# A change to a kernel

A Trainium2 kernel in Tile for eight cores. Each change is traced through the code before it is run; then its result is given, and at the end why.

## The inputs

From the reference program:

~~~python
D_MODEL = 1024
BATCH = 1
SEQ = 1024
DEPTH = 1
CHUNK = 64
Q_BLOCK = 128
HEAD_DIM = 64
A_HEADS = 4
A_VDIM = 2 * HEAD_DIM
B_HEADS = 8
B_LEFT_CHUNKS = 8
B_BAND = (B_LEFT_CHUNKS + 1) * CHUNK
B_REL_CLIP = 128
C_HEADS = 8
T5_BUCKETS = 32
T5_MAX_DIST = 2048
N_BRANCH = 3
A_QK_W = A_HEADS * 2 * HEAD_DIM
A_V_W = A_HEADS * A_VDIM
B_W = B_HEADS * HEAD_DIM
C_W = C_HEADS * HEAD_DIM
IN_WIDTH = 2 * A_QK_W + A_V_W + 3 * B_W + 3 * C_W + C_HEADS + N_BRANCH * D_MODEL
D_FF = -(-8 * D_MODEL // (3 * 256)) * 256
RMS_EPS = 1e-6
NEG_INF = -1e30
kernel_name = "hybrid_gated_diff_band_forget_block"
_drawn_inputs = setup_float32
def setup_float32(seed: int = 0) -> dict:
    key = jax.random.key(0)
    ks = jax.random.split(key, 20)
    f32 = jnp.float32
    nrm = lambda k, shape, s: jax.random.normal(k, shape, f32) * s
    return {
        "x": nrm(ks[0], (BATCH, SEQ, D_MODEL), 1.0),
        "norm_mix_g": 1.0 + nrm(ks[1], (DEPTH, D_MODEL), 0.05),
        "w_in": nrm(ks[2], (DEPTH, D_MODEL, IN_WIDTH), D_MODEL ** -0.5),
        "b_forget": jax.random.uniform(ks[3], (DEPTH, C_HEADS), f32, 2.0, 6.0),
        "diff_lambda": nrm(ks[4], (DEPTH, 4, HEAD_DIM), 0.1),
        "diff_subln_g": 1.0 + nrm(ks[5], (DEPTH, A_VDIM), 0.05),
        "t5_table": nrm(ks[6], (T5_BUCKETS, A_HEADS), 0.5),
        "b_rel_table": nrm(ks[7], (DEPTH, B_REL_CLIP + CHUNK, B_HEADS), 0.5),
        "w_br_a": nrm(ks[8], (DEPTH, A_V_W, D_MODEL), A_V_W ** -0.5),
        "w_br_b": nrm(ks[9], (DEPTH, B_W, D_MODEL), B_W ** -0.5),
        "w_br_c": nrm(ks[10], (DEPTH, C_W, D_MODEL), C_W ** -0.5),
        "w_out": nrm(ks[11], (DEPTH, D_MODEL, D_MODEL), D_MODEL ** -0.5),
        "norm_ffn_g": 1.0 + nrm(ks[12], (DEPTH, D_MODEL), 0.05),
        "w_gate_up": nrm(ks[13], (DEPTH, D_MODEL, 2 * D_FF), D_MODEL ** -0.5),
        "w_down": nrm(ks[14], (DEPTH, D_FF, D_MODEL), D_FF ** -0.5),
        "final_norm_g": 1.0 + nrm(ks[15], (D_MODEL,), 0.05),
    }
def setup_float32(seed=0):
    import zlib
    import numpy as np
    out = dict(_drawn_inputs(seed))
    spreads = {}
    factors = {'diff_lambda': 50.801}
    for name, (base, spread) in spreads.items():
        noise = np.random.default_rng([zlib.crc32(name.encode()), seed]).standard_normal(out[name].shape)
        drawn = base * np.exp(spread * noise) if base else spread * noise
        out[name] = __import__('jax').numpy.asarray(drawn.astype(out[name].dtype))
    for name, factor in factors.items():
        out[name] = (out[name] * factor).astype(out[name].dtype)
    return out
def setup_inputs():
    return {k: jnp.asarray(v).astype(jnp.bfloat16) for k, v in setup_float32(0).items()}
~~~

## The kernel

This version passes the check below. Lines that stand in the diff are not repeated here, as marked.

~~~python
import numpy as np
import ml_dtypes
import concourse.bass as bass
import concourse.tile as tile
from concourse import mybir
from concourse.kernels.custom_comms.operand import get_peer_info
from concourse.libnrt import PhysicalAddress, logical_to_physical_core_id
F32 = mybir.dt.float32
BF = mybir.dt.bfloat16
ACT = mybir.ActivationFunctionType
OP = mybir.AluOpType
P = 128
S = 1024
D = 1024
DC = 8
NT = 8
DFF = 2816
BIG = 1e30
EPS = 1e-6
ALL8 = ("core_a", "core_b", "hbm")
GROUPS = [list(range(8))]
RING = 13
def input_shard_spec():
    return {
# ... lines 25 to 31 stand in the diff
    base = arm.logical - rank
    pas = [
        PhysicalAddress.from_phys(
            logical_to_physical_core_id(base + r, arm.node_id_4, trn_type="TRN2"), node_id=arm.node_id_4
        )
        for r in range(8)
    ]
    return rank, [None] + [get_peer_info(pas[r], pas[0]) for r in range(1, 8)]
def t5_onehot():
    nb = 16
    max_exact = 8
    rel = np.arange(1152) - 1023
    n = np.abs(rel)
    nf = np.maximum(n, 1).astype(np.float32)
    large = max_exact + (
        np.log(nf / np.float32(max_exact)) / np.float32(np.log(2048 / max_exact)) * np.float32(nb - max_exact)
    ).astype(np.int32)
    large = np.minimum(large, nb - 1)
    bucket = np.where(rel > 0, nb, 0) + np.where(n < max_exact, n, large)
    oh = np.zeros((32, 1152), np.float32)
    oh[bucket, np.arange(1152)] = 1.0
    return oh.astype(ml_dtypes.bfloat16)
def kernel(tc, ins, outs):
    nc = tc.nc
    out = outs[0]
    pe, dve, act, pool, sp_ = nc.tensor, nc.vector, nc.scalar, nc.gpsimd, nc.sync
    w_in = ins["w_in"][:, :, :].rearrange("o (k p) c -> p (o k) c", p=P)
    pid_sp = nc.sync.partition_id()
    ident_np = np.eye(P, dtype=np.float32)
    cb = np.zeros((P, 3 * P), np.float32)
    cb[:, 0:P] = ident_np
    cb[:, P:2 * P] = ident_np[::-1]
    cb[:, 2 * P:][np.arange(P)[:, None] < np.arange(P)[None, :]] = BIG
    tri_np = np.triu(np.ones((P, P), np.float32)).view(ml_dtypes.bfloat16)
    cb_d = nc.inline_tensor(np.concatenate([cb.astype(ml_dtypes.bfloat16), tri_np], axis=1), name="cb_c")
    oh_d = nc.inline_tensor(t5_onehot(), name="t5oh_c")
    vrow_d = nc.dram_tensor("vrow", [1, 2048], BF)
    from contextlib import ExitStack
    with ExitStack() as es:
        const = es.enter_context(tc.sbuf_pool(name="const", bufs=1))
        ring = es.enter_context(tc.sbuf_pool(name="ring", bufs=RING))
        ps = es.enter_context(tc.psum_pool(name="ps", bufs=1))
        work = es.enter_context(tc.sbuf_pool(name="work", bufs=2))
        fes = es.enter_context(ExitStack())
        front = fes.enter_context(tc.sbuf_pool(name="front", bufs=1))
        ees = es.enter_context(ExitStack())
        early = ees.enter_context(tc.sbuf_pool(name="early", bufs=1, side="right"))
# ... lines 79 to 101 stand in the diff
        kA = front.tile([P, S], BF, name="kA")
        qB = front.tile([P, S], BF, name="qB")
        qC = front.tile([P, S], BF, name="qC")
        dve.memset(qA[64:128, :], 0.0)
# ... lines 106 to 128 stand in the diff
        wtiles = {}
        wdmas = []
        def sync_after(a, b):
            tc.add_manual_dep(a.ins, b.ins.name,
                              mybir.DependencyInfo(mybir.DependencyClass.Sync, mybir.DependencyReason.DATA),
                              reason="order of transfers")
        def wload(key, shape, src, lag=2):
            t = ring.tile([P, 4096], BF, name=f"w_{key}", tag="w")
            v = t[:, 0:shape[0] * shape[1]].rearrange("p (a b) -> p a b", a=shape[0])
            ins_ = nc.sync.dma_start(out=v, in_=src)
            if not wdmas:
                sync_after(ins_, cc.last_trigger)
            if len(wdmas) >= lag:
                sync_after(ins_, wdmas[-lag])
            wdmas.append(ins_)
            wtiles[key] = v
# ... lines 145 to 151 stand in the diff
            return [nc.sync.dma_start(out=dst, in_=w_in[:, :, bass.ds(col, n)], allow_slow_non_contiguous=True)
                    for dst, col, n in items]
        slices((wa[:, :, 0:64], p64, 64), (wa[:, :, 64:128], 512 + p64, 64),
# ... lines 155 to 172 stand in the diff
            for n in ("a", "c", "b"):
                wload(f"br{n}", (4, 1024), ins["w_br_" + n][:, :, :].rearrange("o (k p) c -> p (o k) c", p=P))
            wo_d = ins["w_out"][:, :, :].rearrange("o (k p) c -> p (o k) c", p=P)
            for h in range(2):
                wload(f"out{h}", (8, 512), wo_d[:, :, h * 512:(h + 1) * 512])
            gu_d = ins["w_gate_up"][:, :, :].rearrange("o (k p) c -> p (o k) c", p=P)
            for j in range(6):
                n = 512 if j < 5 else 256
                wload(f"gt{j}", (8, n), gu_d[:, :, j * 512:j * 512 + n])
                wload(f"up{j}", (8, n), gu_d[:, :, DFF + j * 512:DFF + j * 512 + n])
            wd_d = ins["w_down"][:, :, :].rearrange("o (k p) c -> p (o k) c", p=P)
# ... lines 184 to 225 stand in the diff
            if flip[0]:
                if scale is None:
                    act.copy(dst, src)
                else:
                    act.activation(dst, src, ACT.Identity, scale=scale)
            else:
                if scale is None:
                    dve.tensor_copy(dst, src)
                else:
                    dve.tensor_scalar(dst, src, scale, None, OP.mult)
        va = work.tile([P, 1024], BF, name="va", tag="pb", bufs=3)
        vb = work.tile([P, 1024], BF, name="vb", tag="pb", bufs=3)
        vps = psS("vps")
        vps2 = psG("vps2")
        for n0 in (0, 512):
            pe.matmul(vps[0:1, n0:n0 + 512], t5c[:], oh[:, n0:n0 + 512], start=True, stop=True)
        pe.matmul(vps2[0:1, 0:128], t5c[:], oh[:, 1024:1152], start=True, stop=True)
        act.activation(va[0:1, :], vps[0:1, :], ACT.Copy, scale=-1.0)
        act.activation(vb[0:1, 0:128], vps2[0:1, 0:128], ACT.Copy, scale=-1.0)
        vbb = vb[0:1, 128:896]
        with tc.issue_after(hsc.ins):
            dve.tensor_scalar(vbb[:, 0:511], brow[0:1, 0:1].to_broadcast([1, 511]), -1.0, None, OP.mult)
            dve.tensor_scalar(vbb[:, 511:703], brow[0:1, :], -1.0, None, OP.mult)
            dve.tensor_scalar(vbb[:, 703:768], brow[0:1, 191:192].to_broadcast([1, 65]), -1.0, None, OP.mult)
        nc.sync.dma_start(out=vrow_d[:, 0:1024], in_=va[0:1, :])
        nc.sync.dma_start(out=vrow_d[:, 1024:1920], in_=vb[0:1, 0:896])
        TA = const.tile([P, 1024], BF, name="TA")
        TB = const.tile([P, 640], BF, name="TB")
        vflat = vrow_d[:, :]
        H1 = work.tile([P, 1024], BF, name="H1", tag="pt", bufs=3)
        H2 = work.tile([P, 1024], BF, name="H2", tag="pt", bufs=3)
        nc.sync.dma_start(out=H1[:], in_=bass.AP(vflat.tensor, 0, [[1, P], [1, 1024]]))
        nc.sync.dma_start(out=H2[:, 0:640], in_=bass.AP(vflat.tensor, 1152, [[1, P], [1, 640]]))
        load_rest()
        kBC = front.tile([P, S], BF, name="kBC")
        vv = front.tile([P, NT, 256], BF, name="vv")
        gT = const.tile([P, 3, 8, P], BF, name="gT")
        def gate(b, h):
            pg = psG("pg")
            wt = wtiles[f"g{b}{h}"]
            for c in range(4):
                for k in range(DC):
                    pe.matmul(pg[:, c * P:(c + 1) * P], wt[:, k, c * P:(c + 1) * P], ho[:, k, :],
                              start=(k == 0), stop=(k == DC - 1))
            act.activation(gT[:, b, h * 4:(h + 1) * 4, :], pg[:].rearrange("p (a b) -> p a b", a=4), ACT.Tanh, scale=0.5)
        def sevac(dst, src, scale, eng):
            if eng == 0:
                act.activation(dst, src, ACT.Copy, scale=scale)
# ... lines 274 to 289 stand in the diff
        act.activation(qB[0:64, :], pq[0:64, :], ACT.Copy, scale=-0.125)
# ... lines 291 to 300 stand in the diff
        dve.tensor_copy(TA[:], hps[:])
        hps2 = psS("hps2")
        pe.matmul(hps2[:, 0:512], flipi, H2[:, 0:512], start=True, stop=True)
        pe.matmul(hps2[:, 512:640], flipi, H2[:, 512:640], start=True, stop=True)
        act.copy(TB[:], hps2[:, 0:640])
        pool.memset(TA[0:64, 960:1024], BIG)
        pool.memset(TB[0:64, 576:640], BIG)
        pool.memset(TB[64:128, 0:64], BIG)
# ... lines 309 to 334 stand in the diff
        jobs = [0]
        def attend(br, i):
            lo = max(0, i - 4) if br == "b" else 0
            nb = i + 1 - lo
            w = nb * P
            k0 = lo * P
            q, kk = {"a": (qA, kA), "b": (qB, kBC), "c": (qC, kBC)}[br]
            sp = psS("sp")
            for c in range(0, w, 512):
                n = min(512, w - c)
                last = c + n == w
                pe.matmul(sp[:, c:c + n], q[:, i * P:(i + 1) * P], kk[:, k0 + c:k0 + c + n],
                          start=True, stop=not (last and br == "c"))
                if last and br == "c":
                    pe.matmul(sp[:, w - P:w], ident, cmask, start=False, stop=True)
            if br == "a":
                t = TA[:, 1024 - w:1024]
            elif br == "b":
                t = TB[:, 640 - w:640]
            else:
                t = cbc[:, 0:w]
            sb = work.tile([P, 1024], F32, name="sb", tag="sb", bufs=2)
            mn = work.tile([P, 1], F32, name="mn", tag="mn", bufs=4)
            dve.tensor_tensor_reduce(sb[:, 0:w], t, sp[:, 0:w], 1.0, 3.0e38, OP.add, OP.min, mn[:])
            pb = work.tile([P, 1024], BF, name="pb", tag="pb", bufs=3)
# ... lines 360 to 366 stand in the diff
            pt = work.tile([P, 1024], BF, name="pt", tag="pt", bufs=3)
            dve.tensor_copy(pt[:, 0:w], tp[:, 0:w])
            v0, vn = {"a": (0, 128), "b": (128, 64), "c": (192, 64)}[br]
            po = psO("po")
            for j in range(nb):
                pe.matmul(po[:, 0:vn], pt[:, j * P:(j + 1) * P], vv[:, lo + j, v0:v0 + vn],
                          start=(j == 0), stop=(j == nb - 1))
            dst = {"a": sA, "b": sB, "c": sC}[br]
            act.activation(dst[:, i, :], po[:, 0:vn], ACT.Identity, scale=rl[:])
# ... lines 376 to 388 stand in the diff
        dlv = dl[:].rearrange("p (a b) -> p a b", a=4)
        dve.tensor_tensor(lt[:].rearrange("p (a b) -> p a b", a=2), dlv[:, 0::2, :], dlv[:, 1::2, :], OP.mult)
        dve.reduce_sum(ld[:], lt[:].rearrange("p (a b) -> p a b", a=2), axis=mybir.AxisListType.X)
        act.activation(ld[:], ld[:], ACT.Exp)
# ... lines 393 to 399 stand in the diff
        orr = late.tile([P, 4], F32, name="orr")
# ... lines 401 to 413 stand in the diff
        srcs = {"a": oan[:].rearrange("p a b -> p (a b)"), "b": rB[:].rearrange("p a b -> p (a b)"),
                "c": rC[:].rearrange("p a b -> p (a b)")}
        mT = late.tile([P, 8, P], BF, name="mT")
        acc = late.tile([P, 2, 512], F32, name="acc")
        for step, (bi, n) in enumerate(((0, "a"), (2, "c"), (1, "b"))):
            tp = psG("otp")[:].bitcast(BF)
            for j in range(4):
                pe.transpose(tp[:, j * P:(j + 1) * P], srcs[n][:, j * P:(j + 1) * P], ident)
            o = late.tile([P, 4, P], BF, name=f"oT{n}")
# ... lines 423 to 429 stand in the diff
                        pe.matmul(pb_[:, c * P:(c + 1) * P], wt[:, k, cc_ * P:(cc_ + 1) * P], o[:, k, :],
                                  start=(k == 0), stop=(k == 3))
                gsl = gT[:, bi, h * 4:(h + 1) * 4, :].rearrange("p a b -> p (a b)")
                if step == 0:
                    dve.scalar_tensor_tensor(acc[:, h, :], gsl, 1.0, pb_[:], OP.add, OP.mult)
                else:
                    t = work.tile([P, 512], F32, name="mt", tag="th", bufs=2)[:]
                    dve.scalar_tensor_tensor(t, gsl, 1.0, pb_[:], OP.add, OP.mult)
                    dst = acc[:, h, :] if step == 1 else mT[:, h * 4:(h + 1) * 4, :].rearrange("p a b -> p (a b)")
                    dve.tensor_tensor(dst, acc[:, h, :], t, OP.add)
        fes.close()
        last = es.enter_context(tc.sbuf_pool(name="last", bufs=1, reuse_waits="tile"))
        x1 = late.tile([P, D], F32, name="x1")
        x1b = work.tile([P, D], BF, name="x1b", tag="pb", bufs=3)
        x1j = work.tile([P, D], BF, name="x1j", tag="pb", bufs=3)
# ... lines 445 to 450 stand in the diff
                for k in range(4 * kk_, 4 * kk_ + 4):
                    pe.matmul(pout[:, h * 512:(h + 1) * 512], mT[:, k, :], wtiles[f"out{h}"][:, k, :], start=(k == 0), stop=(k == DC - 1))
        for h in range(2):
            sl = slice(h * 512, (h + 1) * 512)
            dve.scalar_tensor_tensor(x1b[:, sl], pout[:, sl], 0.5, xo[:, sl], OP.mult, OP.add)
            tp = (psT("tpf") if h == 0 else psO("tqf")[:].bitcast(BF))
            for k in range(4):
                pe.transpose(tp[:, k * P:(k + 1) * P], x1b[:, h * 512 + k * P:h * 512 + (k + 1) * P], ident)
            if h == 0:
                dve.tensor_tensor(h2T[:, 0:4, :], tp[:, 0:512].rearrange("p (a b) -> p a b", a=4),
                                  gcol[:, 8:12].unsqueeze(2).to_broadcast([P, 4, P]), OP.mult)
            else:
                for k in range(4):
                    act.activation(h2T[:, 4 + k, :], tp[:, k * P:(k + 1) * P], ACT.Identity, scale=gcol[:, 12 + k:13 + k])
        for h in range(2):
# ... lines 466 to 475 stand in the diff
        aT = late.tile([P, 22, P], BF, name="aT")
# ... lines 477 to 487 stand in the diff
                    for c in range(nch):
                        for k in range(*ks):
                            pe.matmul(dst[:, c * P:(c + 1) * P], wt[:, k, c * P:(c + 1) * P], h2T[:, k, :],
                                      start=(k == 0), stop=(k == DC - 1))
            if j == 0:
                pe.matmul(rps[:, 0:P], onesf[:], rdg[:], start=True, stop=True)
                act.copy(rb[:], rps[:, 0:P])
            gu = work.tile([P, 1024], F32, name="gu", tag="sb", bufs=2)
            th = work.tile([P, 512], F32, name="th", tag="th", bufs=2)
            g3 = gu[:, 0:w].rearrange("p (a b) -> p a b", b=P)
            u3 = gu[:, 512:512 + w].rearrange("p (a b) -> p a b", b=P)
            rbx = rbb.to_broadcast([P, nch, P])
            dve.tensor_tensor(g3, pg[:, 0:w].rearrange("p (a b) -> p a b", b=P), rbx, OP.mult)
            act.activation(th[:, 0:w], gu[:, 0:w], ACT.Tanh, scale=0.5)
            dve.tensor_tensor(u3, pu[:, 0:w].rearrange("p (a b) -> p a b", b=P), rbx, OP.mult)
# ... lines 503 to 535 stand in the diff
~~~

## The check

Each version is built for the chip and then run in the instruction-level simulator with its race detector on. The run must end, and the outputs must be finite and agree with the reference within bounds. A version can fail by a data race, a semaphore race, a deadlock, NaN or inf, wrong values, a read of memory that it has not written, or a refusal by the build. The simulator fills memory that was never written with NaN and refuses most reads of bytes that still belong to an earlier tile. Tile gives a tile its slot at its first write; tiles of one tag take their slots in the order in which the code first writes them, while other ready work may be reordered; a deadlock over slots is found when the kernel is built. The race detector takes semaphore waits and drains, with what follows from them, as order. Queue order serves between TensorE's matmuls and transposes, except in the row-tile case below; on another engine it does not order a compute instruction's write after an earlier compute instruction's read, whatever the distance. It also counts as data races, when nothing orders them, two engines on one PSUM bank and 32-partition quadrant, reads included; two matmuls from different row tiles of one tiling mode into one bank and quadrant; and two Pool instructions in which different Q7 cores both read or both write the same 16 partitions, the cores being counted from each operand's start partition. A wait on an engine's compute instruction covers its earlier compute instructions. Most reads of SBUF or PSUM bytes last written under another tensor's name are refused, padding included.

## Change 1, to the kernel above

~~~diff
--- before.py
+++ after.py
@@ -25,7 +25,6 @@
         "x": (None, ALL8, None),
         "t5_table": (None, ("core_a", "core_b")),
         "b_rel_table": (None, None, ALL8),
-        "b_forget": (None, ALL8),
     }
 def root_peers(arm):
     rank = arm.logical % 8
@@ -79,23 +78,27 @@
         def psS(name):
             return ps.tile([P, 1024], F32, name=name, tag="S", bufs=2)
         def psT(name):
-            return ps.tile([P, 1024], BF, name=name, tag="T", bufs=1)
+            return ps.tile([P, 1024], BF, name=name, tag="T", bufs=2)
         def psG(name):
-            return ps.tile([P, 512], F32, name=name, tag="G", bufs=2)
+            return ps.tile([P, 512], F32, name=name, tag="G", bufs=1)
         def psO(name):
             return ps.tile([P, 512], F32, name=name, tag="O", bufs=1)
         cbt = const.tile([P, 5 * P], BF, name="cbt")
         tri = cbt[:, 3 * P:5 * P].bitcast(F32)
         ident, flipi, cmask = cbt[:, 0:P], cbt[:, P:2 * P], cbt[:, 2 * P:3 * P]
         xo = const.tile([P, D], BF, name="xo")
-        graw = const.tile([16, P], BF, name="graw")
+        graw = const.tile([8, P], BF, name="graw")
+        grawf = const.tile([8, P], BF, name="grawf")
+        wf8 = const.tile([P, DC, 8], BF, name="wf8")
         oh = work.tile([P, 1024], F32, name="oh", tag="sb", bufs=2)[:].bitcast(BF)[0:32, 0:1152]
         t5c = const.tile([32, 1], BF, name="t5c")
         brow = const.tile([1, 192], BF, name="brow")
         gfin = const.tile([P, D], BF, name="gfin")
-        bfg = const.tile([P, 1], BF, name="bfg")
+        bfg = const.tile([P, 8], BF, name="bfg")
         nhalf = const.tile([P, 8], F32, name="nhalf")
         pool.memset(nhalf[:], -0.5)
+        mone = const.tile([P, 1], F32, name="mone")
+        pool.memset(mone[:], -1.0)
         onesf = const.tile([P, P], F32, name="onesf")
         pool.memset(onesf[:], 1.0)
         qA = front.tile([P, S], BF, name="qA")
@@ -106,23 +109,25 @@
         dve.memset(kA[64:128, :], 0.0)
         dve.memset(qB[64:128, :], 0.0)
         dve.memset(qC[0:64, :], 0.0)
-        hTt = early.tile([P, 2, 8, 4, P], BF, name="hT")
+        hTt = early.tile([P, 4, 8, 2, P], BF, name="hT")
+        lfr = const.tile([P, 8, 2], BF, name="lfr")
         rA = const.tile([P, 8, 128], BF, name="rA")
         rB = const.tile([P, 8, 64], BF, name="rB")
         rC = const.tile([P, 8, 64], BF, name="rC")
         ces = es.enter_context(ExitStack())
-        cc = ces.enter_context(tc.collective(replica_groups=GROUPS, shared_outs=[hTt[:], rA[:], rB[:], rC[:]], sems=5))
+        cc = ces.enter_context(tc.collective(replica_groups=GROUPS, shared_outs=[hTt[:], lfr[:], rA[:], rB[:], rC[:]], sems=8))
         def exchange(k, dst, src, **kw):
             inc = cc.remote_dma_broadcast_einops(dst, src, remote_sem=cc.sems[k], **kw)
             cc.wait_inc(cc.sems[k], inc, acquire=[dst])
         def a2a(k, dst, src):
             exchange(k, dst[:], src[:], rearrange="R P S F -> S P R F")
         warm = const.tile([P, 8], F32, name="warm")
-        act.activation(warm[:], nhalf[:], ACT.Exp)
+        act.activation(warm[:], onesf[:, 0:8], ACT.Ln)
         nc.sync.dma_start(out=xo[:], in_=ins["x"][:, :, :].rearrange("o t d -> (o t) d"))
-        act.dma_start(out=graw[0:8, :], in_=ins["norm_mix_g"][:, :].rearrange("o (k p) -> (o k) p", p=P))
+        act.dma_start(out=graw[:], in_=ins["norm_mix_g"][:, :].rearrange("o (k p) -> (o k) p", p=P))
         act.dma_start(out=cbt[:], in_=cb_d[:, :])
-        act.dma_start(out=graw[8:16, :], in_=ins["norm_ffn_g"][:, :].rearrange("o (k p) -> (o k) p", p=P))
+        act.dma_start(out=bfg[:], in_=ins["b_forget"][:, :].partition_broadcast(P).rearrange("p o h -> p (o h)"))
+        act.dma_start(out=wf8[:], in_=w_in[:, :, 4608:4616], allow_slow_non_contiguous=True)
         pool.dma_start(out=t5c[:], in_=ins["t5_table"][:, :])
         pool.dma_start(out=oh, in_=oh_d[:, :])
         pool.dma_start(out=brow[:], in_=ins["b_rel_table"][:, :, :].rearrange("o n h -> o (n h)"))
@@ -145,7 +150,7 @@
         wq = early.tile([P, DC, 128], BF, name="wq")
         wk = early.tile([P, DC, 128], BF, name="wk")
         wa = early.tile([P, DC, 128], BF, name="wa")
-        wv = early.tile([P, DC, 257], BF, name="wv")
+        wv = early.tile([P, DC, 256], BF, name="wv")
         p64 = pid_sp * 64
         vsrc = (pid_sp // 2) * 128
         def slices(*items):
@@ -155,18 +160,17 @@
                (wq[:, :, 0:64], 1536 + p64, 64), (wq[:, :, 64:128], 3072 + p64, 64),
                (wk[:, :, 0:64], 2048 + p64, 64), (wk[:, :, 64:128], 3584 + p64, 64))
         vdmas = slices((wv[:, :, 0:128], 1024 + vsrc, 128), (wv[:, :, 128:192], 2560 + p64, 64),
-                       (wv[:, :, 192:256], 4096 + p64, 64), (wv[:, :, 256:257], 4608 + pid_sp, 1))
+                       (wv[:, :, 192:256], 4096 + p64, 64))
         after_ho = [vdmas[0]]
         dl = const.tile([P, 256], BF, name="dl")
         sg = const.tile([P, 128], BF, name="sg")
         def load_rest():
-            nc.sync.dma_start(out=bfg[:], in_=ins["b_forget"][:, :].partition_broadcast(P).rearrange("p o h -> p (o h)"))
-            wd_first = None
             for b in range(3):
                 for h in range(2):
                     c0 = 4616 + b * 1024 + h * 512
                     wload(f"g{b}{h}", (8, 512), w_in[:, :, c0:c0 + 512])
-                if b == 0:
+                if b == 1:
+                    nc.sync.dma_start(out=grawf[:], in_=ins["norm_ffn_g"][:, :].rearrange("o (k p) -> (o k) p", p=P))
                     nc.sync.dma_start(out=dl[:], in_=ins["diff_lambda"][:, :, :].rearrange("o a b -> o (a b)").partition_broadcast(P).rearrange("p o h -> p (o h)"))
                     nc.sync.dma_start(out=gfin[:], in_=ins["final_norm_g"][:].unsqueeze(0).partition_broadcast(P).rearrange("p o h -> p (o h)"))
                     nc.sync.dma_start(out=sg[:], in_=ins["diff_subln_g"][:, :].partition_broadcast(P).rearrange("p o h -> p (o h)"))
@@ -184,42 +188,55 @@
             for j in range(6):
                 n = 4 if j < 5 else 2
                 wload(f"dn{j}", (n, 1024), wd_d[:, j * 4:j * 4 + n, :])
-        def rsqrt_small(dst, src, n, inv):
-            tmp = work.tile([P, 8], F32, name="rstmp", tag="rstmp")
-            dve.tensor_scalar(tmp[:, 0:n], src, inv, EPS, OP.mult, OP.add)
-            pool.tensor_tensor(dst, tmp[:, 0:n], nhalf[:, 0:n], OP.pow)
         s2x = work.tile([P, 2], F32, name="s2x", tag="s2")
         rx = work.tile([P, 1], F32, name="rx", tag="r2")
-        tmx = work.tile([P, 1], F32, name="tmx", tag="tmx")
         junk = work.tile([P, D], BF, name="jkx", tag="pb", bufs=3)
         act.activation(junk[:, 0:512], xo[:, 0:512], ACT.Square, accum_out=s2x[:, 0:1])
         dve.tensor_tensor_reduce(junk[:, 512:], xo[:, 512:], xo[:, 512:], 1.0, 0.0, OP.mult, OP.add, s2x[:, 1:2])
-        dve.tensor_tensor(s2x[:, 0:1], s2x[:, 0:1], s2x[:, 1:2], OP.add)
-        mv = dve.tensor_scalar(tmx[:], s2x[:, 0:1], 1.0 / D, EPS, OP.mult, OP.add)
-        pool.tensor_tensor(rx[:], tmx[:], nhalf[:, 0:1], OP.pow)
+        dve.tensor_scalar(s2x[:, 0:1], s2x[:, 0:1], s2x[:, 1:2], D * EPS, OP.add, OP.add)
+        pool.tensor_tensor(rx[:], s2x[:, 0:1], nhalf[:, 0:1], OP.pow)
         gcol = const.tile([P, 16], F32, name="gcol")
         gbf = psO("gps")[:].bitcast(BF)
-        pe.transpose(gbf[:, 0:16], graw[:, :], ident[0:16, 0:16])
-        with tc.issue_after(mv.ins):
-            dve.tensor_copy(gcol[:], gbf[:, 0:16])
+        pe.transpose(gbf[:, 0:8], graw[:, :], ident[0:8, 0:8])
         hx = work.tile([P, D], BF, name="hx", tag="pt", bufs=3)
-        dve.tensor_scalar(hx[:, 0:512], xo[:, 0:512], rx[:], None, OP.mult)
-        hsc = dve.tensor_scalar(hx[:, 512:], xo[:, 512:], rx[:], None, OP.mult)
+        dve.tensor_scalar(hx[:, 0:512], xo[:, 0:512], rx[:], 32.0, OP.mult, OP.mult)
+        hsc = dve.tensor_scalar(hx[:, 512:], xo[:, 512:], rx[:], 32.0, OP.mult, OP.mult)
+        with tc.issue_after(hsc.ins):
+            dve.tensor_copy(gcol[:, 0:8], gbf[:, 0:8])
         ho = const.tile([P, DC, P], BF, name="ho")
         tp = psT("tpx")
-        tq = psG("tqx")[:].bitcast(BF)
+        tq = psT("tqx")
         for k in range(8):
             pe.transpose((tp if k < 4 else tq)[:, (k % 4) * P:(k % 4 + 1) * P], hx[:, k * P:(k + 1) * P], ident)
-        dve.tensor_tensor(ho[:, 0:4, :], tp[:, 0:512].rearrange("p (a b) -> p a b", a=4),
-                          gcol[:, 0:4].unsqueeze(2).to_broadcast([P, 4, P]), OP.mult)
+        for k0 in (0, 2):
+            dve.tensor_tensor(ho[:, k0:k0 + 2, :], tp[:, k0 * P:(k0 + 2) * P].rearrange("p (a b) -> p a b", a=2),
+                              gcol[:, k0:k0 + 2].unsqueeze(2).to_broadcast([P, 2, P]), OP.mult)
         for k in range(4, 8):
             evh = act.activation(ho[:, k, :], tq[:, (k - 4) * P:(k - 3) * P], ACT.Identity, scale=gcol[:, k:k + 1])
         sync_after(after_ho[0], evh)
-        for q in range(2):
+        for q in range(4):
             exchange(q, hTt[:, q].rearrange("p r k t -> p r (k t)"),
-                     ho[:, 4 * q:4 * q + 4, :].rearrange("p k t -> p (k t)"), repeat="R p f -> S p R f")
+                     ho[:, 2 * q:2 * q + 2, :].rearrange("p k t -> p (k t)"), repeat="R p f -> S p R f")
+        fps = psO("fps")
+        for k in range(DC):
+            pe.matmul(fps[:, 0:8], ho[:, k, :], wf8[:, k, :], start=(k == 0), stop=(k == DC - 1))
+        bff = const.tile([P, 8], F32, name="bff")
+        fcol = const.tile([P, 8], F32, name="fcol")
+        fab = const.tile([P, 8], F32, name="fab")
+        lfs = const.tile([P, 8, 2], BF, name="lfs")
+        lfsf = lfs[:].rearrange("p a b -> p (a b)").bitcast(F32)
+        with tc.issue_after(evh.ins):
+            with tc.issue_after(hsc.ins):
+                dve.tensor_copy(bff[:], bfg[:])
+                dve.tensor_tensor(fcol[:], fps[:, 0:8], bff[:], OP.add)
+                dve.scalar_tensor_tensor(fab[:], fcol[:], -1.0, fcol[:], OP.mult, OP.max)
+                act.activation(fab[:], fab[:], ACT.Exp, scale=-1.0)
+                act.activation(fab[:], fab[:], ACT.Ln, bias=1.0)
+                dve.scalar_tensor_tensor(lfsf, fcol[:], 0.0, fab[:], OP.min, OP.subtract)
+        a2a(4, lfr, lfs)
+        lfv = lfr[:].rearrange("p a b -> p (a b)").bitcast(F32)
         def hTk(k, r0, rn):
-            return hTt[:, k // 4, r0:r0 + rn, k % 4, :]
+            return hTt[:, k // 2, r0:r0 + rn, k % 2, :]
         flip = [0]
         def evac(dst, src, scale=None):
             flip[0] ^= 1
@@ -274,16 +291,16 @@
             else:
                 dve.tensor_scalar(dst, src, scale, None, OP.mult)
         wps = psG("wps")
-        for _ in range(8):
+        for _ in range(5):
             pe.matmul(wps[:], ho[:, 0, :], ho[:, 0:4, :], start=True, stop=True)
         pa = psS("pa")
         pq = psS("pq")
-        pk = [psG("pk0"), psG("pk1")]
+        pk = [psG("pk0"), psO("pk1")]
         HS = [slice(0, 512), slice(512, 1024)]
-        for q in range(2):
+        for q in range(4):
             for wt_, dst in ((wa, lambda hh: pa[:, HS[hh]]), (wq, lambda hh: pq[:, HS[hh]]), (wk, lambda hh: pk[hh][:])):
                 for hh in range(2):
-                    for k in range(4 * q, 4 * q + 4):
+                    for k in range(2 * q, 2 * q + 2):
                         pe.matmul(dst(hh), wt_[:, k, :], hTk(k, 4 * hh, 4), start=(k == 0), stop=(k == DC - 1))
         dve.tensor_copy(kA[0:64, :], pa[64:128, :])
         act.activation(qA[0:64, :], pa[0:64, :], ACT.Copy, scale=-0.125)
@@ -291,10 +308,16 @@
         dve.tensor_scalar(qC[64:128, :], pq[64:128, :], -0.125, None, OP.mult)
         act.copy(kBC[:, 0:512], pk[0][:])
         dve.tensor_copy(kBC[:, 512:1024], pk[1][:])
-        bff = const.tile([P, 1], F32, name="bff")
-        with tc.issue_after(hsc.ins):
-            dve.tensor_copy(bff[:], bfg[:])
-        fcol = const.tile([P, 8], F32, name="fcol")
+        lex = const.tile([P, 8], F32, name="lex")
+        dve.tensor_tensor_scan(lex[:], onesf[:, 0:8], lfv, 0.0, OP.mult, OP.add)
+        dve.tensor_tensor(lex[:], lex[:], lfv, OP.subtract)
+        cbc = front.tile([P, S], F32, name="cbc")
+        cps = psS("cps")
+        for i in range(NT):
+            lr = work.tile([P, P], F32, name="lr", tag="lr")
+            dve.tensor_scalar(lr[:], tri, lfv[:, i:i + 1], lex[:, i:i + 1], OP.mult, OP.add)
+            pe.matmul(cps[:, i * P:(i + 1) * P], onesf[:], lr[:], start=True, stop=True)
+        act.copy(cbc[:], cps[:])
         hps = psS("hps")
         for n0 in (0, 512):
             pe.matmul(hps[:, n0:n0 + 512], flipi, H1[:, n0:n0 + 512], start=True, stop=True)
@@ -309,26 +332,8 @@
         def vproj(i):
             pv = psG("pv")
             for k in range(DC):
-                pe.matmul(pv[:, 0:257], hTk(k, i, 1).rearrange("p a b -> p (a b)"), wv[:, k, :], start=(k == 0), stop=(k == DC - 1))
-            dve.tensor_scalar(fcol[:, i:i + 1], pv[:, 256:257], bff[:], None, OP.add)
+                pe.matmul(pv[:, 0:256], hTk(k, i, 1).rearrange("p a b -> p (a b)"), wv[:, k, :], start=(k == 0), stop=(k == DC - 1))
             evac(vv[:, i, :], pv[:, 0:256])
-        cbc = front.tile([P, S], F32, name="cbc")
-        fab = const.tile([P, 8], F32, name="fab")
-        lf = const.tile([P, 8], F32, name="lf")
-        lex = const.tile([P, 8], F32, name="lex")
-        def make_cbc():
-            dve.scalar_tensor_tensor(fab[:], fcol[:], -1.0, fcol[:], OP.mult, OP.max)
-            act.activation(fab[:], fab[:], ACT.Exp, scale=-1.0)
-            act.activation(fab[:], fab[:], ACT.Ln, bias=1.0)
-            dve.scalar_tensor_tensor(lf[:], fcol[:], 0.0, fab[:], OP.min, OP.subtract)
-            dve.tensor_tensor_scan(lex[:], onesf[:, 0:8], lf[:], 0.0, OP.mult, OP.add)
-            dve.tensor_tensor(lex[:], lex[:], lf[:], OP.subtract)
-            cps = psS("cps")
-            for i in range(NT):
-                lr = work.tile([P, P], F32, name="lr", tag="lr")
-                dve.tensor_scalar(lr[:], tri, lf[:, i:i + 1], lex[:, i:i + 1], OP.mult, OP.add)
-                pe.matmul(cps[:, i * P:(i + 1) * P], onesf[:], lr[:], start=True, stop=True)
-            act.copy(cbc[:], cps[:])
         sA = const.tile([P, NT, 128], BF, name="sA")
         sB = const.tile([P, NT, 64], BF, name="sB")
         sC = const.tile([P, NT, 64], BF, name="sC")
@@ -360,7 +365,7 @@
             ls = work.tile([P, 1], F32, name="ls", tag="ls", bufs=4)
             act.activation(pb[:, 0:w], sb[:, 0:w], ACT.Exp, bias=mn[:], scale=-1.0, accum_out=ls[:])
             rl = work.tile([P, 1], F32, name="rl", tag="rl", bufs=4)
-            dve.reciprocal(rl[:], ls[:])
+            pool.tensor_tensor(rl[:], ls[:], mone[:], OP.pow)
             tp = psT("ptp")
             for j in range(nb):
                 pe.transpose(tp[:, j * P:(j + 1) * P], pb[:, j * P:(j + 1) * P], ident)
@@ -376,13 +381,12 @@
         for i in range(8):
             vproj(i)
             attend("a", i)
-        make_cbc()
         ees.close()
         late = es.enter_context(tc.sbuf_pool(name="late", bufs=1, side="right", reuse_waits="tile"))
-        a2a(2, rA, sA)
+        a2a(5, rA, sA)
         for i in range(8):
             attend("c", i)
-        a2a(3, rC, sC)
+        a2a(6, rC, sC)
         lt = late.tile([P, 128], F32, name="lt")
         ld = late.tile([P, 2], F32, name="ld")
         lam = late.tile([P, 1], F32, name="lam")
@@ -393,7 +397,7 @@
         dve.tensor_tensor(lam[:], ld[:, 1:2], ld[:, 0:1], OP.subtract)
         dve.tensor_scalar(lam[:], lam[:], -0.2, None, OP.add)
         sgs = late.tile([P, 128], F32, name="sgs")
-        dve.tensor_scalar(sgs[:], sg[:], 0.8, None, OP.mult)
+        dve.tensor_scalar(sgs[:], sg[:], 0.8 * 128 ** 0.5, None, OP.mult)
         oa = late.tile([P, 4, 128], F32, name="oa")
         dve.scalar_tensor_tensor(oa[:], rA[:, 1::2, :], lam[:], rA[:, 0::2, :], OP.mult, OP.add)
         oss = late.tile([P, 4], F32, name="oss")
@@ -401,13 +405,14 @@
         oj = work.tile([P, D], BF, name="oj", tag="pb", bufs=3)[:, 0:512].rearrange("p (a b) -> p a b", a=4)
         for h in range(4):
             dve.tensor_tensor_reduce(oj[:, h, :], oa[:, h, :], oa[:, h, :], 1.0, 0.0, OP.mult, OP.add, oss[:, h:h + 1])
-        rsqrt_small(orr[:], oss[:], 4, 1.0 / 128)
+        dve.tensor_scalar(oss[:], oss[:], 128 * EPS, None, OP.add)
+        pool.tensor_tensor(orr[:], oss[:], nhalf[:, 0:4], OP.pow)
         oan = late.tile([P, 4, 128], BF, name="oan")
         for h in range(4):
             dve.scalar_tensor_tensor(oan[:, h, :], oa[:, h, :], orr[:, h:h + 1], sgs[:], OP.mult, OP.mult)
         for i in range(7, -1, -1):
             attend("b", i)
-        a2a(4, rB, sB)
+        a2a(7, rB, sB)
         for b, h in ((0, 0), (0, 1), (1, 0), (1, 1), (2, 0), (2, 1)):
             gate(b, h)
         ces.close()
@@ -423,7 +428,7 @@
             dve.tensor_copy(o[:].rearrange("p a b -> p (a b)"), tp[:, 0:512])
             wt = wtiles[f"br{n}"]
             for h in range(2):
-                pb_ = psG("pbr")
+                pb_ = psG("pbr") if h == 0 or step == 0 else psT("pbr")[:].bitcast(F32)
                 for c in range(4):
                     cc_ = h * 4 + c
                     for k in range(4):
@@ -445,6 +450,9 @@
         s2 = late.tile([P, 2], F32, name="s2")
         r2 = late.tile([P, 1], F32, name="r2")
         h2T = late.tile([P, DC, P], BF, name="h2T")
+        gbf = psO("gps2")[:].bitcast(BF)
+        pe.transpose(gbf[:, 0:8], grawf[:, :], ident[0:8, 0:8])
+        dve.tensor_copy(gcol[:, 8:16], gbf[:, 0:8])
         pout = psS("pout")
         for kk_ in range(2):
             for h in range(2):
@@ -466,10 +474,10 @@
             sl = slice(h * 512, (h + 1) * 512)
             dve.scalar_tensor_tensor(x1[:, sl], pout[:, sl], 0.5, xo[:, sl], OP.mult, OP.add)
             act.activation(x1j[:, sl], x1[:, sl], ACT.Square, accum_out=s2[:, h:h + 1])
-        dve.tensor_tensor(s2[:, 0:1], s2[:, 0:1], s2[:, 1:2], OP.add)
-        rsqrt_small(r2[:], s2[:, 0:1], 1, 1.0 / D)
+        dve.tensor_scalar(s2[:, 0:1], s2[:, 0:1], s2[:, 1:2], D * EPS, OP.add, OP.add)
+        pool.tensor_tensor(r2[:], s2[:, 0:1], nhalf[:, 0:1], OP.pow)
         rdg = work.tile([P, P], F32, name="rdg", tag="lr")
-        dve.tensor_scalar(rdg[:], ident, r2[:], None, OP.mult)
+        dve.tensor_scalar(rdg[:], ident, r2[:], 32.0, OP.mult, OP.mult)
         rps = psO("rps")
         rb = late.tile([P, P], F32, name="rb")
         rbb = rb[:].unsqueeze(1)
@@ -477,11 +485,8 @@
         for j in range(6):
             nch = 4 if j < 5 else 2
             w = nch * P
-            if j % 2 == 0:
-                pp = psS("fgu")
-                pg, pu = pp[:, 0:512], pp[:, 512:1024]
-            else:
-                pg, pu = psG("fg"), psG("fu")
+            pp = psS("fgu")
+            pg, pu = pp[:, 0:512], pp[:, 512:1024]
             for ks in ((0, 8),):
                 for dst, nm in ((pg, "gt"), (pu, "up")):
                     wt = wtiles[f"{nm}{j}"]
@@ -503,33 +508,64 @@
             dve.scalar_tensor_tensor(th[:, 0:w], th[:, 0:w], 1.0, gu[:, 0:w], OP.add, OP.mult)
             dve.tensor_tensor(aT[:, j * 4:j * 4 + nch, :].rearrange("p a b -> p (a b)"), th[:, 0:w], gu[:, 512:512 + w], OP.mult)
         x2 = work.tile([P, D], F32, name="x2", tag="sb", bufs=2)
-        s3 = late.tile([P, 2], F32, name="s3")
+        x2g = work.tile([P, 256], F32, name="x2g", tag="lr2", bufs=1)
+        s3 = late.tile([P, 3], F32, name="s3")
         r3 = late.tile([P, 1], F32, name="r3")
         junk = work.tile([P, D], BF, name="junk", tag="pb", bufs=3)
-        yo = last.tile([P, D], BF, name="yo")
-        for h in range(2):
-            pd = psG("pdn")
-            for k in range(22):
-                pe.matmul(pd[:], aT[:, k, :], wtiles[f"dn{k // 4}"][:, k % 4, h * 512:(h + 1) * 512], start=(k == 0), stop=(k == 21))
-            sl = slice(h * 512, (h + 1) * 512)
-            dve.scalar_tensor_tensor(x2[:, sl], pd[:], 0.5, x1[:, sl], OP.mult, OP.add)
-            act.activation(junk[:, sl], x2[:, sl], ACT.Square, accum_out=s3[:, h:h + 1])
-        dve.tensor_tensor(s3[:, 0:1], s3[:, 0:1], s3[:, 1:2], OP.add)
-        rsqrt_small(r3[:], s3[:, 0:1], 1, 1.0 / D)
-        dve.scalar_tensor_tensor(yo[:], x2[:], r3[:], gfin[:], OP.mult, OP.mult)
-        ya = last.tile([P, 8, D], BF, name="ya")
+        y01 = work.tile([P, D], BF, name="y01", tag="pt", bufs=3)
+        z = work.tile([P, 258], BF, name="z", tag="z", bufs=1)
+        ya = last.tile([P, 8, 768], BF, name="ya")
+        za = last.tile([P, 8, 258], BF, name="za")
         pool.memset(ya[:], 0.0)
-        with tc.collective(replica_groups=GROUPS, shared_outs=[ya[:]], sems=1) as fc:
+        pool.memset(za[:], 0.0)
+        od = out[:, :, :].rearrange("o (r p) d -> p (o r) d", p=P)
+        chunks = ((0, 512), (512, 768), (768, 1024))
+        pds = (psG("pd0"), psO("pd1"), psT("pd2")[:].bitcast(F32))
+        with tc.collective(replica_groups=GROUPS, shared_outs=[ya[:], za[:]], sems=2) as fc:
+            for ci, (c0, c1) in enumerate(chunks):
+                pd = pds[ci]
+                for k in range(22):
+                    pe.matmul(pd[:, 0:c1 - c0], aT[:, k, :], wtiles[f"dn{k // 4}"][:, k % 4, c0:c1], start=(k == 0), stop=(k == 21))
+                dve.scalar_tensor_tensor(x2[:, c0:c1], pd[:, 0:c1 - c0], 0.5, x1[:, c0:c1], OP.mult, OP.add)
+                act.activation(junk[:, c0:c1], x2[:, c0:c1], ACT.Square, accum_out=s3[:, ci:ci + 1])
+                if ci < 2:
+                    dve.tensor_tensor(y01[:, c0:c1], x2[:, c0:c1], gfin[:, c0:c1], OP.mult)
+                if ci == 1:
+                    dve.tensor_scalar(s3[:, 0:1], s3[:, 0:1], s3[:, 1:2], D * EPS, OP.add, OP.add)
+                    for arm in tc.SwitchCoreId([mybir.EngineType.Pool], n=256):
+                        rank, peers = root_peers(arm)
+                        if rank:
+                            p_ = peers[rank]
+                            for a0, a1 in chunks[:2]:
+                                fc.remote_dma(ya[:, rank, a0:a1], y01[:, a0:a1], remote_sem=fc.sems[0], pid=p_.peer_pid,
+                                              routing_id=p_.peer_routing_id, dma_engine_mask=p_.peer_dma_mask)
+                        else:
+                            fc.wait_entry_barrier(synchronizes=[ya[:]])
+                            fc.wait_inc(fc.sems[0], 2 * sum(p.peer_dma_mask.bit_count() for p in peers[1:]), acquire=[ya[:]])
+            dve.tensor_tensor(s3[:, 0:1], s3[:, 0:1], s3[:, 2:3], OP.add)
+            pool.tensor_tensor(r3[:], s3[:, 0:1], nhalf[:, 0:1], OP.pow)
+            dve.tensor_tensor(x2g[:], x2[:, 768:1024], gfin[:, 768:1024], OP.mult)
+            r32 = z[:, 256:258].bitcast(F32)
+            dve.tensor_scalar(z[:, 0:256], x2g[:], r3[:], 32.0, OP.mult, OP.mult)
+            dve.tensor_scalar(r32, r3[:], 32.0, None, OP.mult)
             for arm in tc.SwitchCoreId([mybir.EngineType.Pool], n=256):
                 rank, peers = root_peers(arm)
                 if rank:
                     p_ = peers[rank]
-                    fc.remote_dma(ya[:, rank, :], yo[:], remote_sem=fc.sems[0], pid=p_.peer_pid,
+                    fc.remote_dma(za[:, rank, :], z[:], remote_sem=fc.sems[1], pid=p_.peer_pid,
                                   routing_id=p_.peer_routing_id, dma_engine_mask=p_.peer_dma_mask)
                 else:
-                    fc.wait_entry_barrier(synchronizes=[ya[:]])
-                    fc.wait_inc(fc.sems[0], sum(p.peer_dma_mask.bit_count() for p in peers[1:]), acquire=[ya[:]])
-        od = out[:, :, :].rearrange("o (r p) d -> p (o r) d", p=P)
-        act.dma_start(out=od[:, 0, :], in_=yo[:])
-        nc.sync.dma_start(out=od[:, 1:4, :], in_=ya[:, 1:4, :])
-        act.dma_start(out=od[:, 4:8, :], in_=ya[:, 4:8, :])
+                    fc.wait_entry_barrier(synchronizes=[za[:]])
+                    fc.wait_inc(fc.sems[1], sum(p.peer_dma_mask.bit_count() for p in peers[1:]), acquire=[za[:]])
+        act.dma_start(out=od[:, 0, 768:1024], in_=z[:, 0:256])
+        dve.tensor_scalar(y01[:, 0:768], y01[:, 0:768], r32, None, OP.mult)
+        act.dma_start(out=od[:, 0, 0:768], in_=y01[:, 0:768])
+        nc.sync.dma_start(out=od[:, 1:8, 768:1024], in_=za[:, 1:8, 0:256])
+        for r in range(1, 8):
+            rr_ = za[:, r, 256:258].bitcast(F32)
+            if r in (3, 7):
+                act.activation(ya[:, r, :], ya[:, r, :], ACT.Identity, scale=rr_)
+            else:
+                dve.tensor_scalar(ya[:, r, :], ya[:, r, :], rr_, None, OP.mult)
+        nc.sync.dma_start(out=od[:, 1:4, 0:768], in_=ya[:, 1:4, :])
+        act.dma_start(out=od[:, 4:8, 0:768], in_=ya[:, 4:8, :])
~~~

### Trace

1. Hunks in order.
- Spec: `b_forget` is no longer sharded.
- PSUM: T goes to 2 slots, G to 1. `graw` is halved; `grawf`, `wf8`, `mone` are new; `bfg` is [P,8].
- `hTt` becomes [P,4,8,2,P]; `lfr` is shared; 8 semaphores. Loads move to the act queue.
- `wv` has 256 columns; `grawf`, `dl`, `gfin`, `sg` load at b==1.
- Norms use the raw sum, with 32 folded in later.
- Four exchanges; log-forget values are computed locally and sent by `a2a(4)`.
- Projections run in four quarters; `pk1` is in O; `cbc` is built early.
- `rl` moves to Pool. `a2a` indices become 5, 6, 7.
- `pbr` partly in T; `gps2` is new; `fgu` always in S.
- The tail has three chunks, two switches, `ya` and `za`, and scaling at the root.

2. PSUM space. S: 1024 F32 is 4 KiB, two banks, two slots: 4 banks. T: 1024 BF is one bank, two slots: 2. G 1, O 1. The sum is 8 banks, exactly the PSUM.

3. SBUF in bytes, with 32-byte padding. Ring 13×8192=106496. Const about 27808. Front: four of 2048, `kBC` 2048, `vv` 4096, `cbc` 4096: 18432. Early: 16384+6144+4096=26624. Work: sb 8192, pb 6144, pt 6144, lr 1024, th 4096, `x2g` 1024, `z` 544, small 512: 27680. Total 207040 against about 208 KiB (the Trainium skill's SBUF page: 224 less 16 KiB). Later, `late` is about 25.9 KB in place of 26.6, and `last` is 12288+4128=16416 in place of front's 18432. It fits.

4. Can the single G slot close a cycle? First writes run `vps2`, `wps`, `pk0`, `pv`…, `pg`…, `otp`, `pbr`, `pd0`. `vps2` is read by act, which needs nothing later. `wps` has no reader. `pk0` is copied to `kBC` before any `pv`. Each `pv` is evacuated alone. `otp` is copied to `o` before `pbr` starts. No holder waits for a successor.

5. O: `gps`, `fps`, `pk1`, `po`…, `gps2`, `tqf`, `rps`, `pd1`. `fps` needs `ho`, which needs `gcol`, the read that frees `gps`. `fcol` frees `fps` and needs only `bff` and the matmuls. `pk1` follows. `gps2` is freed by `dve.tensor_copy(gcol[:, 8:16], ...)`, before `tqf`. S: `vps`, `pa`, `pq`, `cps`, `hps`, `hps2`; `cps` needs `lr` from `lfv` and the release of `vps`/`pa`, all earlier work. T: `tpx` and `tqx` hold two slots, freed by the `ho` writes. Ordered throughout.

6. Does `start=True` damage a neighbouring group? In the quarters, `pa` and `pq` halves are each one 512-column bank, `pk0` and `pk1` different tiles. First trip q=0 uses k 0,1 with start at 0; q=1 uses 2,3; q=3 uses 6,7 with stop at 7. One open group per bank. `pbr` finishes each c before the next c starts, so cleared bits belong to completed columns, whose data stays. `psT("pbr")[:].bitcast(F32)` is [P,512], one bank, with F32 output.

7. Layout: `hTt[:, q]` receives `ho[:, 2q:2q+2]`; `hTk` uses `k // 2`, `k % 2`. k=0 gives (0,0), k=5 gives (2,1), k=7 gives (3,1). Consistent.

8. Forget path. Column offset: 1536+1536+1536=4608, gates from 4616; `wf8` takes 4608:4616. `fps` puts tokens on partitions, heads on columns. `bfg` broadcasts 8 biases. `lfsf` is the F32 view of `lfs`, all 32 bytes written. `R P S F -> S P R F` sends head s to core s, landing at block r. So `lfv[:, i]` is token tile i of this core's head, as the removed `fcol[:, i]` was. The scan, subtraction and `lr` loop are the removed block's. Halves of fp32 words travel as BF bits; a copy without cast leaves them alone, since nothing computes on the BF view.

9. `cc.last_trigger` in the first `wload` now also follows `a2a(4)`. Does that need any ring weight? `lfs` needs `wf8` and `bfg`, both on the act queue. No cycle. Exchange indices 0–3, 4, 5, 6, 7 are distinct and within `sems=8`.

10. `grawf` is read at `gps2`, written by the sync DMA at b==1. `gcol[:, 8:16]` is read by `h2T` after that copy in the code. Transposes of 8 columns have an even, contiguous output.

11. Scale: rsqrt(sum + D·EPS)·32 equals rsqrt(mean + EPS), since 32²=1024. `oss` adds 128·EPS, and `sgs` carries 128**0.5. `rdg` and `hx` carry 32. `rl` is `ls` to the power -1, SBUF operands only, `mone` memset by Pool at the start. Values agree.

12. Is the new Pool `rl` a Q7 conflict with `pool.memset(TB[64:128, 0:64], BIG)`, whose cores are counted from 64? `rl`, `ls` and `mone` are other bytes than `TB`, but the rule needs no shared memory: the cores differ on partitions 64–127, as they do between this memset and `pool.memset(onesf[:], 1.0)` in the passing kernel. Pool writes of `rl` are at start partition 0 every time, the same cores.

13. Tail. Chunk widths 512, 256, 256 fill x2; `s3` columns 0, 1, 2. At ci 1, `s3[:,0]` gets 0+1+D·EPS; after the loop column 2 is added. `fc.sems[0]` gets two transfers per peer, and the root waits for `2 * sum(...)`; `fc.sems[1]` gets one and the wait is for `sum(...)`. Both are full totals, so no partial increment meets them. `z` has all 258 columns written before sending: 0:256 and `r32`. Offset r·516+512 is a multiple of 4, so `rr_` is aligned.

14. Can the root's Pool wait hang? Peers send `y01` before their own `r3`, and need from the root only entry into `fc`, which precedes the loop. The root then does `r3` and the second switch. `wait_entry_barrier` is called a second time with `za`; its body is not printed, and no line shows it consuming anything.

15. `dve.tensor_scalar(y01[:, 0:768], y01[:, 0:768], r32, ...)` overwrites the source of two remote DMAs. Who orders the write after those reads? On peers the reads are `fc.remote_dma(ya[:, rank, a0:a1], y01[:, a0:a1], ...)` inside a switch arm. The write stands after the `with` of `fc` closes, and `y01` is a pool tile, so its accesses are in the tracked history and a semaphore wait is generated for write after read. How a remote DMA reports its own completion is not shown; this remains the thinnest place.

16. On peers, `ya` and `za` hold the Pool zeros, so the in-place scaling is 0·0, finite. On the root both are acquired in the arms, rows 1–7 only are read, and out slices 0:768 and 768:1024 are disjoint.

17. Weighing: no certain fault is found. The riskiest new access is the in-place `y01` scaling, closed by tile tracking of the `remote_dma` source; next is the repeated barrier wait. The forecast is a pass, with a data race on `y01` as the likeliest alternative.

Verdict before the run: it passes the check (chance of passing: 72 in 100).

### Result

The version produced NaN or inf.

~~~text
concourse.bass_interp.WorkerFailure: Worker process crashed during simulation: 1 (exit code 1), 2 (exit code 1), 3 (exit code 1), 4 (exit code 1), 5 (exit code 1), 6 (exit code 1), 8 (exit code 1)
Worker 1 raised bass_rust.NonfiniteError: lfs_222 has 1 nan elements, 0.390625%
(The other workers' errors are in this exception's `raised`, and on stderr.)
~~~

## Trying a fix

Worker 1 reports one NaN in `lfs_222`, 0.390625%, so 256 values were examined: 128 partitions times 2 BF, one head's block of `lfs`. The change writes fp32 log-forget values through `lfsf` and sends them with `a2a(4, lfr, lfs)` as BF. The lower half of an fp32 word is mantissa bits; when its eight exponent bits are all ones and its fraction is not zero, it reads as a BF NaN, though the word is finite. The transfer's source must be finite in its own dtype. A rounded BF value plus a BF remainder supplies that and keeps about 16 bits, with shapes, dtype and semaphores unchanged. The receiver adds both. `z[:, 256:258]` makes the same slip with `r32`, so it gets the same pair.

~~~diff
--- before.py
+++ after.py
@@ -225,5 +225,5 @@
         fab = const.tile([P, 8], F32, name="fab")
         lfs = const.tile([P, 8, 2], BF, name="lfs")
-        lfsf = lfs[:].rearrange("p a b -> p (a b)").bitcast(F32)
+        lfsf = const.tile([P, 8], F32, name="lfsf")
         with tc.issue_after(evh.ins):
             with tc.issue_after(hsc.ins):
@@ -233,7 +233,9 @@
                 act.activation(fab[:], fab[:], ACT.Exp, scale=-1.0)
                 act.activation(fab[:], fab[:], ACT.Ln, bias=1.0)
-                dve.scalar_tensor_tensor(lfsf, fcol[:], 0.0, fab[:], OP.min, OP.subtract)
+                dve.scalar_tensor_tensor(lfsf[:], fcol[:], 0.0, fab[:], OP.min, OP.subtract)
+                dve.tensor_copy(lfs[:, :, 0], lfsf[:])
+                dve.tensor_tensor(lfs[:, :, 1], lfsf[:], lfs[:, :, 0], OP.subtract)
         a2a(4, lfr, lfs)
-        lfv = lfr[:].rearrange("p a b -> p (a b)").bitcast(F32)
+        lfv = const.tile([P, 8], F32, name="lfv")[:]
         def hTk(k, r0, rn):
             return hTt[:, k // 2, r0:r0 + rn, k % 2, :]
@@ -310,4 +312,5 @@
         dve.tensor_copy(kBC[:, 512:1024], pk[1][:])
         lex = const.tile([P, 8], F32, name="lex")
+        dve.tensor_tensor(lfv, lfr[:, :, 0], lfr[:, :, 1], OP.add)
         dve.tensor_tensor_scan(lex[:], onesf[:, 0:8], lfv, 0.0, OP.mult, OP.add)
         dve.tensor_tensor(lex[:], lex[:], lfv, OP.subtract)
@@ -546,7 +549,9 @@
             pool.tensor_tensor(r3[:], s3[:, 0:1], nhalf[:, 0:1], OP.pow)
             dve.tensor_tensor(x2g[:], x2[:, 768:1024], gfin[:, 768:1024], OP.mult)
-            r32 = z[:, 256:258].bitcast(F32)
+            r32 = late.tile([P, 1], F32, name="r32")[:]
             dve.tensor_scalar(z[:, 0:256], x2g[:], r3[:], 32.0, OP.mult, OP.mult)
             dve.tensor_scalar(r32, r3[:], 32.0, None, OP.mult)
+            dve.tensor_copy(z[:, 256:257], r32)
+            dve.tensor_tensor(z[:, 257:258], r32, z[:, 256:257], OP.subtract)
             for arm in tc.SwitchCoreId([mybir.EngineType.Pool], n=256):
                 rank, peers = root_peers(arm)
@@ -562,6 +567,8 @@
         act.dma_start(out=od[:, 0, 0:768], in_=y01[:, 0:768])
         nc.sync.dma_start(out=od[:, 1:8, 768:1024], in_=za[:, 1:8, 0:256])
+        rsc = late.tile([P, 8], F32, name="rsc")
+        dve.tensor_tensor(rsc[:, 1:8], za[:, 1:8, 256], za[:, 1:8, 257], OP.add)
         for r in range(1, 8):
-            rr_ = za[:, r, 256:258].bitcast(F32)
+            rr_ = rsc[:, r:r + 1]
             if r in (3, 7):
                 act.activation(ya[:, r, :], ya[:, r, :], ACT.Identity, scale=rr_)
~~~

Every BF element sent is now an ordinary rounded number, so neither transfer can show a NaN made from mantissa bits. The pair loses about one part in 2^17, far below the BF rounding elsewhere. Four small F32 tiles add at most 128 bytes per partition, where the trace's total leaves about 5,800 free. Sending order and announced counts stay as they were. The main risk is a later fault that the early stop hid, such as a race in the tail's rewriting of `y01`. Chance of passing: 77 in 100.

The patched version passed the check.

The run confirms that the NaN is gone and that no later fault stops the patched version, which was not run on a chip. It quiets the check: the fp32 words were already finite, and the pair sends the same quantities. It gives up exactness, since the remainder is rounded to BF, and adds a few DVE instructions. The same mend at `z` has no run that tested it alone.

## Why change 1 failed

The message reports a NaN element of `lfs`, a BF tile that holds fp32 words: the bytes were tested as bf16, whatever they mean to a later fp32 view. The patched run bears this out, since a NaN in the fp32 values themselves would have stayed in the rounded pair. That the element was met when `a2a(4, lfr, lfs)` read `lfs` is likely, as the count fits one receiver's slice. Before the change `lf` was an F32 tile, read only as F32 on its own core, so its lower halves were never taken for numbers.

On a chip (not run) the exchange, whose two dtypes are equal, would move the bits unchanged and `lfv` would read good fp32, so only the checker objects.

The trace in hindsight. Step 8 went wrong. It says that the halves of fp32 words "travel as BF bits; a copy without cast leaves them alone, since nothing computes on the BF view". That argues about arithmetic, and assumed without checking that the simulator does not test a transfer's elements for finiteness. The stated check lists NaN or inf among the ways in which a version fails. With uniform bits about one lower half in 256 is a bf16 NaN, so about four among a core's 1024 words, and a NaN on some core was nearly certain.

The passing kernel's `tri` packs fp32 into the BF tile `cbt`, but its words are only 0.0 and 1.0, whose lower halves are zero.

Step 13 checked `r32` in `z` only for being written before the send and for alignment; its lower halves carried the same risk, and the failing run did not get as far as a report on it.

Step 14 treats the root as held by a Pool wait. By default `wait_inc` holds no engine; later accesses to the acquired buffers wait. The possible race on `y01` in step 15 stands in the patched version too, which still scales `y01` in place, and its run reported none.

To carry over. When a change packs computed fp32 words into a bf16 tile and sends that tile, check the lower halves as bf16 numbers: in this simulator a transfer read under the tile's dtype can fail on a NaN pattern although the fp32 value is finite.
